# A change to a kernel

A Trainium2 kernel in raw Bass. Each change is traced through the code before it is run; then its result is given, and at the end why.

## The inputs

From the reference program:

~~~python
D_MODEL = 1024
BATCH = 1
SEQ = 512
DEPTH = 1
HEAD_DIM = 64
MIX_WIDTH = D_MODEL
A_WIDTH = MIX_WIDTH // 2
B_WIDTH = MIX_WIDTH - A_WIDTH
A_HEADS = A_WIDTH // HEAD_DIM
B_HEADS = B_WIDTH // (2 * HEAD_DIM)
DIL_PATTERNS = ((128, 1), (512, 4), (2048, 16))
BAND_BLOCK = 128
Q_BLOCK = 128
N_EXPERTS = 32
TOP_K = 4
D_FF = D_MODEL
SWIGLU_LIMIT = 7.0
SWIGLU_ALPHA = 1.702
MOE_BLOCK = 128
RMS_EPS = 1e-6
ATTN_SCALE = HEAD_DIM ** -0.5
IN_SIZES = (A_WIDTH, A_WIDTH, A_WIDTH, B_WIDTH, B_WIDTH, B_WIDTH)
IN_WIDTH = sum(IN_SIZES)
IN_SPLITS = tuple(int(v) for v in np.cumsum(IN_SIZES)[:-1])
CHUNK = 64
EPS = 1e-6
SSM_WIDTH = 512
SSM_GROUP = 16
SSM_GROUPS = SSM_WIDTH // SSM_GROUP
SSM_STATE = 64
DT_MIN = 1e-3
DT_MAX = 1e-1
ATT_HEADS = 8
HEAD_DIM_2 = 128
ATT_WIDTH = ATT_HEADS * HEAD_DIM_2
N_BRANCHES = 2
IN_COLS = SSM_WIDTH + 3 * ATT_WIDTH + ATT_HEADS + N_BRANCHES * D_MODEL
PEER_HEADS = 8
PEER_KEYS = 128
PEER_EXPERTS = PEER_KEYS * PEER_KEYS
PEER_QUERY = 256
def setup_inputs(seed=0):
    out = dict(first_inputs(seed))
    for name, value in second_inputs(seed + 1).items():
        if name != "x":
            out[name + "_2"] = value
    return out
def setup_inputs(seed=0):
    import zlib
    import numpy as np
    out = dict(_drawn_inputs(seed))
    spreads = {}
    factors = {'norm1_g': 2.876,
     'a_q_norm_g': 8.0,
     'a_k_norm_g': 8.0,
     'b_q_norm_g': 5.492,
     'b_k_norm_g': 4.921,
     'lambda_q1': 8.0,
     'lambda_q2': 3.049,
     'diff_norm_g': 4.054,
     'b_router': 4.961,
     'b_gate_up': 8.0,
     'b_down': 8.0,
     'mix_norm_g_2': 6.57,
     'ssm_a_re_2': 64.0,
     'ssm_a_im_2': 37.848,
     'ssm_log_step_2': 38.888,
     'ssm_b_re_2': 51.016,
     'ssm_b_im_2': 50.744,
     'ssm_c_re_2': 49.728,
     'ssm_c_im_2': 51.296,
     'q_norm_g_2': 8.0,
     'k_norm_g_2': 8.0,
     'ffn_norm_g_2': 25.499}
    for name, (base, spread) in spreads.items():
        noise = np.random.default_rng([zlib.crc32(name.encode()), seed]).standard_normal(out[name].shape)
        drawn = base * np.exp(spread * noise) if base else spread * noise
        out[name] = jnp.asarray(drawn.astype(out[name].dtype))
    for name, factor in factors.items():
        out[name] = (out[name] * factor).astype(out[name].dtype)
    return out
~~~

## The kernel

This version passes the check below. Parts that the changes do not touch are left out, as marked.

~~~python
import math
from contextlib import ExitStack
import numpy as np
import concourse.bass as bass
from concourse import mybir
F32 = mybir.dt.float32
BF16 = mybir.dt.bfloat16
F32R = mybir.dt.float32r
I32 = mybir.dt.int32
U32 = mybir.dt.uint32
ALU = mybir.AluOpType
ACT = mybir.ActivationFunctionType
AX = mybir.AxisListType
ds = bass.ds
P = 128
SEQ = 512
TT = SEQ // P
D = 1024
KT = D // P
CH = 512
EPS = 1e-6
# ... lines 22 to 24 left out
NE, TOPK = 32, 4
DFF = 1024
NBLK = (SEQ * TOPK + NE * (P - 1)) // P + 1
SWIGLU_LIMIT, SWIGLU_ALPHA = 7.0, 1.702
SSM_G, SSM_H, SSM_N = 32, 16, 64
PAIRS, PW, SUB = SSM_G // 2, 2 * SSM_H, 4
FH, FHD = 8, 128
# ... lines 32 to 36 left out
        self.sem, self.n, self.i, self.per = sem, 0, None, 0
    def on(self, eng):
        self.eng = eng
        return self
# ... lines 41 to 43 left out
        at = self.n if self.i is None else self.base + self.i * self.per + (self.n - self.base)
        wait(self.eng, self.sem, at)
    def go(self, ins):
        ins.then_inc(self.sem, 1)
        self.n += 1
    def loop(self, i, per):
        self.i, self.per, self.base = i, per, self.n
# ... lines 51 to 58 left out
def emit(nc, t, out, ctx):
    era = []
    def sem(name):
        stack = ctx.enter_context(ExitStack())
        s = stack.enter_context(nc.semaphore(name))
        era.append((stack, s))
        return s
# ... lines 66 to 74 left out
    def sb(stack, name, shape, dt=F32):
        return stack.enter_context(nc.sbuf_tensor(name, shape, dt))
    ps = ctx.enter_context(nc.psum_tensor("ps", [P, 8, CH], F32))
    dve_steps, act_steps, pool_steps = Steps(sem("dve_steps")), Steps(sem("act_steps")), Steps(sem("pool_steps"))
    s_sc, s_ga, s_yg = sem("slots_scattered"), sem("expert_rows_here"), [sem(f"y_rows{k}") for k in range(TT * TOPK)]
    era.clear()
    x_sb = sb(ctx, "x_sb", [P, TT, D])
    ident = sb(ctx, "ident", [P, P])
    ones = sb(ctx, "ones", [P, P])
    tri_before = sb(ctx, "tri_before", [P, P])
    tri_upto = sb(ctx, "tri_upto", [P, P])
    iota_row = sb(ctx, "iota_row", [P, P])
    small = sb(ctx, "small", [P, 64])
    mag_sub = sb(ctx, "mag_sub", [P, PAIRS])
    d_b, d_c, d_turn = (nc.dram_tensor(f"ssm_{x}", [4, P, 1024], F32, kind="Internal").ap() for x in ("b", "c", "turn"))
    y_rows = nc.dram_tensor("y_rows", [NBLK * P, D], F32, kind="Internal").ap()
# ... lines 91 to 175 left out
    def turn(pe, src, s_done, s_taken, kt=KT, banks=(4, 5), at=0, ready=None):
# ... lines 177 to 184 left out
    def turned(act, dst, s_done, s_taken, kt=KT, banks=(4, 5), at=0):
# ... lines 186 to 188 left out
    def turned_high(act, dst, s_done, s_high, kt=KT):
# ... lines 190 to 192 left out
    def turned_low(dve, dst, s_high, s_taken, kt=KT):
# ... lines 194 to 201 left out
    def inverse_root(dve, mean, root, tmp, s_root):
        dve.wait_ge(*s_root)
        dve_steps(dve.reciprocal(root, root))
        dve_steps(dve.tensor_tensor(tmp, root, root, ALU.mult))
        dve_steps(dve.tensor_tensor(tmp, tmp, mean, ALU.mult))
        dve_steps(dve.tensor_scalar(tmp, tmp, -0.5, 1.5, ALU.mult, ALU.add))
        dve_steps(dve.tensor_tensor(mean, root, tmp, ALU.mult))
    def attend(block, name, heads, per, dv, dims, source, scale_of, gain_col, bias_of, make_bias, v_of, o_dst, tens):
        qkn, qT, kT, S, PT, nmin, den = (tens[k] for k in ("qkn", "qT", "kT", "S", "PT", "nmin", "den"))
        RS, RP, RB = 5, 3, 3
# ... lines 212 to 214 left out
        s_nq, s_nk, s_tq, s_tk, s_q, s_k, s_sc, s_s, s_p, s_pt, s_pte, s_pv, s_o = (
            sem(f"{name}_{x}") for x in ("q_normed", "k_normed", "q_turned", "k_turned", "q_here", "k_here", "scores", "shifted", "probs",
                                         "probs_turned", "probs_t_here", "values", "heads"))
# ... lines 218 to 358 left out
    mod = sb(first, "mod", [P, 6 * D])
# ... lines 360 to 372 left out
    stage = ExitStack()
    RING = 3
    BANKS_A = 4
# ... lines 376 to 398 left out
    with nc.Block() as block:
        @block.gpsimd
        def _(pool):
# ... lines 402 to 410 left out
            pool.iota(iota_row[:, :], [[1, P]], base=0, channel_multiplier=0,
                      allow_small_or_imprecise_dtypes=True).then_inc(s_const, 1)
            pool.iota(negdist[:, :], [[1, SEQ]], base=-(SEQ - P), channel_multiplier=-1,
                      allow_small_or_imprecise_dtypes=True).then_inc(s_const, 1)
# ... lines 415 to 628 left out
        def _(pe):
            pe.wait_ge(s_sig, 2)
            for n in range(12):
# ... lines 632 to 634 left out
                for k in range(KT):
                    mm = pe.matmul(ps[:, n % BANKS_A, :], c_rep[:, k, :], wbuf[n % RING][:, k * CH:(k + 1) * CH],
                                   start=(k == 0), stop=(k == KT - 1))
                mm.then_inc(s_mm_a, 1)
                if n == 3:
                    for b in range(8):
# ... lines 641 to 643 left out
                        for x in range(4):
                            pair, c = divmod(4 * b + x, 2)
                            tr = pe.transpose(ps[:, 4 + b % 2, x * P:(x + 1) * P],
                                              b_pow[:, c, pair, :, :].rearrange("p s w -> p (s w)"), ident[:, :])
                        tr.then_inc(s_lbt, 1)
                if n == 6:
                    pe.wait_ge(s_el, 2)
                    pe.wait_ge(s_blh, 8)
                    for b in range(4):
                        for x in range(4):
                            pair = 4 * b + x
                            for c in range(2):
                                mm = pe.matmul(ps[0:PW, 4 + b, x * P:(x + 1) * P], bc_in[:, 0, pair, c, :],
# ... lines 657 to 660 left out
    rms = small[:, 8:12]
    root, tmp = small[:, 12:16], small[:, 16:20]
    def norm_block(name, block, gain, g_src, scale_at, shift_at, hh, hTT, gemm=None, evac=None, weights_moving=True, next_loads=None,
                   keep=None):
        s_ss, s_sq, s_root, s_g, s_h, s_tp, s_tpe, s_tph = (
            sem(f"{name}_{x}") for x in ("sums", "mean", "root", "gain", "h", "turned", "taken", "turned_high"))
# ... lines 667 to 728 left out
    stage = ExitStack()
    hT = [sb(stage, f"hT_{x}", [P, KT, SEQ], F32R) for x in ("high", "low")]
    gain = sb(stage, "gain", [P, D])
# ... lines 732 to 736 left out
    stage = ExitStack()
# ... lines 738 to 747 left out
    tens = dict(qkn=sb(stage, "qkn", [P, 2, 2, TT, P]), qT=sb(stage, "qT", [P, 3, SEQ]), kT=sb(stage, "kT", [P, 3, 2, SEQ]),
                S=sb(stage, "S", [P, 5, SEQ]), PT=sb(stage, "PT", [P, 3, TT, P]), nmin=sb(stage, "nmin", [P, 10]),
# ... lines 750 to 799 left out
        at = kinds[2 * (n // 4) + c] + n % 4 * P
# ... lines 801 to 808 left out
        at = 2 * SEQ + i * HD if i < 8 else 5 * SEQ + (i - 8) // 2 * 2 * HD
# ... lines 810 to 828 left out
    with nc.Block() as block:
# ... lines 830 to 842 left out
        def _(dve):
# ... lines 844 to 849 left out
            mean = small[:, 24:40]
# ... lines 851 to 856 left out
            for m in range(TT):
                dve_steps(dve.tensor_tensor(ob_out[:, m, :, :], ob_out[:, m, :, :],
                                            mean[:, 4 * m:4 * m + 4].unsqueeze(2).to_broadcast([P, 4, P]), ALU.mult))
                dve_steps(dve.tensor_tensor(ob_out[:, m, :, :], ob_out[:, m, :, :],
                                            diff_g.unsqueeze(1).to_broadcast([P, 4, P]), ALU.mult))
    stage.close()
    def out_projection(name, src, w, gate_at, prepare=None, ready=None):
        stage = ExitStack()
        srcT = [sb(stage, f"{name}T_{x}", [P, KT, SEQ], F32R) for x in ("high", "low")]
        scr = sb(stage, f"{name}_scr", [P, CH])
        gemm = Gemm(stage, name, [(1, CH, lambda n: w[0, :, :]), (1, CH, lambda n: w[1, :, :])])
        s_tp, s_tpe, s_tph = (sem(f"{name}_{x}") for x in ("turned", "taken", "turned_high"))
        with nc.Block() as block:
# ... lines 870 to 878 left out
            def _(pe):
                turn(pe, lambda m, k: src[:, m, k * P:(k + 1) * P], s_tp, s_tpe, ready=ready)
                pe.wait_ge(s_tpe, KT)
                gemm.products(pe, lambda c, k, m: srcT[c][:, k, m * P:(m + 1) * P])
            @block.vector
            def _(dve):
                def add(n, i, m, bank):
                    xs = x_sb[:, m, n * CH:(n + 1) * CH]
                    if gate_at is None:
                        dve.tensor_tensor(xs, bank, xs, ALU.add).then_inc(gemm.s_bank, 1)
                    else:
                        dve_steps(dve.tensor_tensor(scr[:, :], bank, mod[:, gate_at + n * CH:gate_at + (n + 1) * CH], ALU.mult))
                        dve.sem_inc(gemm.s_bank, 1)
                        dve_steps(dve.tensor_tensor(xs, xs, scr[:, :], ALU.add))
                dve_steps.on(dve)
                if prepare is not None:
                    prepare(dve)
                turned_low(dve, srcT, s_tph, s_tpe)
                gemm.first(dve, gemm.low)
                gemm.split(dve, gemm.low, add)
        stage.close()
    out_projection("mix", o_mix, t["w_out"], 2 * D)
    att.close()
    moe = ExitStack()
    gate = sb(moe, "gate", [P, TT, TOPK])
    gate_all = sb(moe, "gate_all", [P, TT, NE])
    dest_i = sb(moe, "dest_i", [P, TOPK, TT], I32)
    slot_ids = sb(moe, "slot_ids", [P, NBLK + 1], I32)
# ... lines 907 to 920 stand in the diff
    top_v = sb(route, "top_v", [P, TT, 8])
    top_i = sb(route, "top_i", [P, TT, 8], U32)
    top_f = sb(route, "top_f", [P, TT, TOPK])
    gsum = sb(route, "gsum", [P, TT])
    onehot = sb(route, "onehot", [P, TOPK, TT, NE])
    rtmp4 = sb(route, "rtmp4", [P, TT, NE])
    chosen = sb(route, "chosen", [P, TT, NE])
    count = sb(route, "count", [P, NE])
    nblocks = sb(route, "nblocks", [P, NE])
    ends = sb(route, "ends", [P, NE])
# ... lines 931 to 975 stand in the diff
                    pe.matmul(ps[:, 1, m * NE:(m + 1) * NE], (tri_before if n == m else ones)[:, :], chosen[:, n, :],
                              start=(n == 0), stop=(n == m))
# ... lines 978 to 1055 stand in the diff
    sg = sb(stage, "sg", [P, CH])
    um = sb(stage, "um", [P, CH])
# ... lines 1058 to 1071 stand in the diff
            def gather(j):
                pool.wait_ge(s_xt, j * 2 + 2)
                pool.tensor_copy(cur[:, :], slot_ids[:, ds(j, 1)]).then_inc(s_cur, 1)
                pool.wait_ge(s_cur, 1)
                pool.sem_clear(s_cur)
# ... lines 1077 to 1083 stand in the diff
            pool.wait_ge(s_rowf, 3)
            used = pool.value_load(used_i[0:1, 0:1], min_val=1, max_val=NBLK - 1)
            with pool.Fori(0, NBLK - 1) as j:
                with pool.If(j < used):
                    gather(j + 1)
        @block.sync
# ... lines 1090 to 1107 stand in the diff
                    for n in range(AHEAD, UNITS):
                        load(j, e, n)
                    e = sp.value_load(blk_i[0:1, ds(j + 1, 1)], min_val=0, max_val=NE - 1)
                    for n in range(AHEAD):
                        load(j + 1, e, n)
        @block.tensor
        def _(pe):
            def turn_rows(j):
                pe.wait_ge(s_ga, (j + 1) * 16)
                for half in range(2):
                    for n in range(4):
                        k = half * 4 + n
                        tr = pe.transpose(ps[:, half, n * P:(n + 1) * P], xe[:, k * P:(k + 1) * P], ident[:, :])
# ... lines 1121 to 1127 stand in the diff
                    def unit(n, bank, lhs, half, first, last, between=None):
                        pe.wait_ge(s_wl, j * UNITS + (RAW + n + 1))
                        for k in range(4):
                            if between is not None and k == 2:
                                between()
                            tile = slice(k * P, (k + 1) * P)
                            mm = three(pe, ps[:, bank, :], lhs[0][:, half, tile], lhs[1][:, half, tile],
                                       w_hi[:, n % SPLIT, k * CH:(k + 1) * CH], w_lo[:, n % SPLIT, k * CH:(k + 1) * CH],
                                       first and k == 0, last and k == 3)
                        return mm
                    def gate_up(c):
                        bank = halves[c]
                        unit(2 * c, bank, (xT_hi, xT_lo), 0, True, False).then_inc(s_used, 1)
                        unit(2 * c + 1, bank, (xT_hi, xT_lo), 1, False, False)
                        if c == 0:
                            pe.wait_ge(s_pick, j + 1)
                        pe.matmul(ps[:, bank, :], pick[:, :], b_part[:, bank * CH:(bank + 1) * CH],
                                  start=False, stop=True).then_inc(s_used, 1)
                    def turn_hidden(half):
                        pe.wait_ge(s_act, j * 2 + half + 2)
                        for n in range(4):
                            tr = pe.transpose(ps[:, 4 + half, n * P:(n + 1) * P], hid[:, half, n * P:(n + 1) * P],
                                              ident[:, :])
                        tr.then_inc(s_at, 1)
                    def down(half):
                        pe.wait_ge(s_hl, j * 2 + half + 1)
                        for c in range(2):
                            if half == 0:
                                pe.wait_ge(s_y, j * 2 + c + 1)
                            between = (lambda: turn_hidden(1)) if half == 0 and c == 1 else None
                            unit(8 + 2 * half + c, 6 + c, (hidT_hi, hidT_lo), half, half == 0, half == 1, between).then_inc(s_used, 1)
                    pe.wait_ge(s_xl, j * 2 + 2)
# ... lines 1160 to 1168 left out
        def _(act):
            def high(j, n):
                act.wait_ge(s_raw[n % RAW], (j * 2 + (n // RAW + 1)) * 16)
                act.wait_ge(s_used, j * UNITS + n + 1)
                act.activation(w_hi[:, n % SPLIT, :], w_raw[:, n % RAW, :], ACT.Copy).then_inc(s_wh, 1)
            def rows_high(j):
                for half in range(2):
                    act.wait_ge(s_xt, j * 2 + 2 + half + 1)
# ... lines 1177 to 1182 left out
            def store_before(j):
# ... lines 1184 to 1187 left out
                act.wait_ge(s_y, j * 2 + 2)
                act.dma_start(y_rows[ds((j - 1) * P, P), :], y_sb[:, :]).then_inc(s_st, 16)
            def sigmoid(j, half):
                act.wait_ge(s_gm, j * 2 + half + 1)
                act.activation(sg[:, :], gm[:, :], ACT.Sigmoid, scale=SWIGLU_ALPHA).then_inc(s_sg, 1)
            def hidden_high(j, half):
                act.wait_ge(s_at, j * 2 + half + 1)
                act.activation(hidT_hi[:, half, :], ps[:, 4 + half, :], ACT.Copy).then_inc(s_hh, 1)
            def body(j, first):
                high(j, 3)
                high(j, 4)
                sigmoid(j, 0)
# ... lines 1200 to 1206 left out
                sigmoid(j, 1)
# ... lines 1208 to 1210 left out
                hidden_high(j, 1)
                high(j + 1, 0)
                rows_high(j + 1)
                high(j + 1, 1)
                high(j + 1, 2)
            body(0, True)
            used = act.value_load(used_i[0:1, 0:1], min_val=1, max_val=NBLK - 1)
            with act.Fori(1, NBLK) as j:
                with act.If(j < used):
                    body(j, False)
            store_before(used)
            act.wait_ge(s_st, used * 16 + 16)
            act.sem_inc(s_done, 1)
        @block.vector
        def _(dve):
            def low(j, n):
                dve.wait_ge(s_wh, j * UNITS + n + 1)
                dve.tensor_tensor(w_lo[:, n % SPLIT, :], w_raw[:, n % RAW, :], w_hi[:, n % SPLIT, :].bitcast(F32),
                                  ALU.subtract).then_inc(s_wl, 1)
            def rows_low(j):
                for half in range(2):
                    dve.wait_ge(s_xh, j * 2 + half + 1)
                    dve.tensor_tensor(xT_lo[:, half, :], ps[:, half, :], xT_hi[:, half, :].bitcast(F32),
                                      ALU.subtract).then_inc(s_xl, 1)
            dve_steps.on(dve)
# ... lines 1236 to 1249 stand in the diff
                with dve.If(j < used):
                    def clamp_gate(half):
                        dve.wait_ge(s_act, j * 2 + half + 1)
                        dve.wait_ge(s_used, j * UNITS + (SPLIT + 4 * half + 2))
                        dve.tensor_scalar(gm[:, :], ps[:, half, :], SWIGLU_LIMIT, None, ALU.min).then_inc(s_gm, 1)
                    def gate_times_sigmoid(half):
                        dve.wait_ge(s_sg, j * 2 + half + 1)
                        dve.tensor_tensor(gm[:, :], gm[:, :], sg[:, :], ALU.mult).then_inc(s_es, 1)
                    def hidden(half):
                        dve.wait_ge(s_used, j * UNITS + (SPLIT + 4 * half + 4))
                        dve.tensor_scalar(um[:, :], ps[:, 2 + half, :], SWIGLU_LIMIT, -SWIGLU_LIMIT, ALU.min,
                                          ALU.max).then_inc(s_es, 1)
                        dve.wait_ge(s_es, j * 4 + half * 2 + 2)
                        dve.scalar_tensor_tensor(out=hid[:, half, :], in0=um[:, :], scalar=1.0, in1=gm[:, :],
                                                 op0=ALU.add, op1=ALU.mult).then_inc(s_act, 1)
                    def hidden_low(half):
                        dve.wait_ge(s_hh, j * 2 + half + 1)
                        dve.tensor_tensor(hidT_lo[:, half, :], ps[:, 4 + half, :], hidT_hi[:, half, :].bitcast(F32),
                                          ALU.subtract).then_inc(s_hl, 1)
                    dve.tensor_scalar(pick[:, :], row_f[0:96, :].to_broadcast([96, P]), blk_f[0:96, ds(j, 1)], None,
                                      ALU.is_equal).then_inc(s_pick, 1)
                    low(j, 3)
                    clamp_gate(0)
                    low(j, 4)
                    gate_times_sigmoid(0)
                    low(j, 5)
                    hidden(0)
# ... lines 1277 to 1283 left out
                    hidden(1)
# ... lines 1285 to 1292 left out
    stage = ExitStack()
    yk = sb(stage, "yk", [P, TT * TOPK, D])
    acc = sb(stage, "acc", [P, D])
    b_dn = sb(stage, "b_dn", [NE, D])
    gT = sb(stage, "gT", [NE, SEQ])
    s_bd2, s_gt, s_gte, s_bias = (sem(f"combine_{x}") for x in ("bias_here", "gates_turned", "gates_here", "bias"))
    with nc.Block() as block:
# ... lines 1300 to 1310 left out
        def _(pe):
            for m in range(TT):
                tr = pe.transpose(ps[0:NE, 7, m * P:(m + 1) * P], gate_all[:, m, :], ident[:, :])
# ... lines 1314 to 1316 left out
            for m in range(TT):
                for c in range(2):
                    mm = pe.matmul(ps[:, 2 * m + c, :], gT[:, m * P:(m + 1) * P], b_dn[:, c * CH:(c + 1) * CH],
# ... lines 1320 to 1348 left out
    stage = ExitStack()
    h3T = [sb(stage, f"h3T_{x}", [P, KT, SEQ], F32R) for x in ("high", "low")]
    gain3 = sb(stage, "gain3", [P, D])
    DEEP, UK = 3, 2
    w_raw = sb(stage, "win_raw", [P, DEEP, UK * CH])
# ... lines 1354 to 1369 left out
    for at, kind in enumerate(CHUNKS):
        src = (t["w_ug_2"][0, :, :] if kind == "u" else t["w_f_2"] if kind == "f" else t["w_ug_2"][at - 1, :, :] if kind == "g" else
# ... lines 1372 to 1380 left out
        sem(f"norm3_{x}") for x in ("sums", "mean", "root", "gain", "h", "turned", "taken", "turned_high"))
    s_wld = [sem(f"win_ld{s}") for s in range(DEEP)]
    s_high, s_low, s_used, s_mm, s_bank = (sem(f"win_{x}") for x in ("split_high", "split_low", "used", "mm", "bank"))
    s_tb, s_tt, s_tc = ([sem(f"ssm_{x}_table{s}") for s in range(2)] for x in ("b", "turn", "c"))
    s_u, s_uh, s_v, s_vu, s_z, s_y, s_yh, s_yt, s_yhi, s_ylo, s_gl = (
# ... lines 1386 to 1397 left out
    with nc.Block() as block:
        @block.sync
        def _(sp):
            sp.dma_start(gain3[:, :], t["mix_norm_g_2"].partition_broadcast(P)).then_inc(s_g, 16)
            for x in range(NU):
                if x >= DEEP:
                    sp.wait_ge(s_low, x - DEEP + 1)
                src = units[x][2]
# ... lines 1406 to 1425 left out
        def _(pe):
            def unit(x):
                at, kind, _, ks, width, head, tail = units[x]
# ... lines 1429 to 1432 left out
                for m in range(4):
                    if head and at:
                        pe.wait_ge(s_bank, 4 * (at - 1) + m + 1)
                    for n, k in enumerate(ks):
# ... lines 1437 to 1443 left out
                        mm = three(pe, ps[:, m, 0:width], *l, *r, head and n == 0, tail and k == ks[-1])
# ... lines 1445 to 1448 left out
            def turn_u():
                pe.wait_ge(s_bank, 4)
                for q in range(4):
                    for j in range(4):
                        tr = pe.transpose(ps[:, 4 + q, j * P:(j + 1) * P],
                                          u_rows[:, 4 * q + j, :, :].rearrange("p s w -> p (s w)"), ident[:, :])
                    tr.then_inc(s_u, 1)
            def inputs(q):
# ... lines 1457 to 1460 left out
                for c in range(2):
                    for j in range(4):
                        mm = pe.matmul(ps[:, 4 + c, j * P:(j + 1) * P], tab_b[:, q % 2, j, c, :], u_sub[:, 4 * q + j, :],
                                       start=True, stop=True)
                mm.then_inc(s_v, 1)
            def outputs(q):
# ... lines 1467 to 1470 left out
                for j in range(4):
                    to = ps[:, 6, j * P:(j + 1) * P]
                    pe.matmul(to, u_sub[:, 4 * q + j, :], tab_l[:, q % 2, j, :], start=True, stop=False)
                    for c in range(2):
                        mm = pe.matmul(to, zst[:, q % 2, c, j, 0:P], tab_c[:, q % 2, j, c, :], start=False, stop=c == 1)
                mm.then_inc(s_y, 1)
            def turn_y(q):
# ... lines 1478 to 1480 left out
                for s in range(SUB):
                    tr = pe.transpose(ps[:, 7, s * P:(s + 1) * P], y_rows2[:, s, q * P:(q + 1) * P], ident[:, :])
# ... lines 1483 to 1648 left out
        sem(f"forget_{x}") for x in ("inputs", "consts", "abs", "logs", "cum", "cum_f", "turned", "cum_here", "bias", "bias_here",
                                     "squared", "reduced", "roots", "first"))
    with nc.Block() as block:
# ... lines 1652 to 1712 left out
        def _(pe):
            pe.wait_ge(s_fl, 1)
            for m in range(TT):
                for n in range(m + 1):
                    mm = pe.matmul(ps[:, 0, m * FH:(m + 1) * FH], (tri_upto if n == m else ones)[:, :], f_log[:, n, :],
# ... lines 1718 to 1720 left out
            for m in range(TT):
                tr = pe.transpose(ps[0:FH, 1, m * P:(m + 1) * P], cum_f[:, m, :], ident[:, :])
# ... lines 1723 to 1730 left out
    stage = ExitStack()
    bias_d = sb(stage, "bias_d", [P, 2, TT, P])
    tens = dict(qkn=sb(stage, "fqkn", [P, 2, 2, TT, P]), qT=sb(stage, "fqT", [P, 3, SEQ]), kT=sb(stage, "fkT", [P, 3, 1, SEQ]),
                S=sb(stage, "fS", [P, 5, SEQ]), PT=sb(stage, "fPT", [P, 3, TT, P]), nmin=sb(stage, "fnmin", [P, 10]),
# ... lines 1735 to 1760 left out
    DENSE = (TT - 1) * P
    selT = sb(peer, "selT", [P, 2, 5, P])
    h4_s = sb(peer, "h4_s", [P, D])
    NG = P // GROUP
# ... lines 1765 to 1781 left out
    stage = ExitStack()
# ... lines 1783 to 1790 left out
    stage = ExitStack()
# ... lines 1792 to 1830 left out
    s_hi, s_lo, s_used, s_pa, s_gelu, s_hot, s_dist, s_hota, s_hotp, s_gb, s_gt2, s_gst = (
        sem(f"peer_{x}") for x in ("high", "low", "split_used", "dots", "gelu", "one_hots", "distances", "gated_hots", "pool_hots", "gate_products",
                                   "gates_spread", "gates_stored"))
    s_ast = [sem(f"peer_act_stored{s}") for s in range(NA)]
    s_gin, s_ain = ([sem(f"peer_{x}{s}") for s in range(2)] for x in ("gates_here", "act_here"))
    s_wf, s_wh, s_wl, s_po, s_add, s_outd, s_xb = (
        sem(f"peer_{x}") for x in ("weights", "weights_high", "weights_low", "outputs", "added", "stored", "x_back"))
# ... lines 1838 to 1858 left out
    plan, count, at = [[] for _ in range(2 * NG)], [0] * TT, 0
# ... lines 1860 to 1869 left out
    left, at = 2 * SEL, 0
# ... lines 1871 to 1873 left out
        at, left = at + c, left - c
    assert left == 0
    exp_at, sel_at, scores_at, count = {}, {}, {}, [0] * TT
    for n in range(NG):
        for kind, x, c in plan[n]:
# ... lines 1879 to 1888 left out
    places = [((), (3,), (2, 6), (1, 4, 7))[len(rounds)] for rounds in rounds_in]
# ... lines 1890 to 1916 left out
            def gather(g):
                if g == 0:
                    pool.wait_ge(s_xr, 16)
                    pool.wait_ge(s_sel, SPARSE + 1)
                if g == MIDDLE_AT:
                    pool.wait_ge(s_scr, 4 * TT)
                    pool.wait_ge(s_sel, TT)
                if g == LATE_AT:
                    pool.wait_ge(s_gst, 16 * HALVES)
                if before_of[g] >= 0:
                    pool.wait_ge(s_rd, before_of[g] + 1)
                k = g % SEL
                pool.indirect_dma_start(homes[home_of[g]], None, u_table if g < SEL else v_table,
                                        bass.IndirectOffsetOnAxis(ap=row_id[:, k:k + 1], axis=0)).then_inc(s_row[home_of[g]], 16)
# ... lines 1931 to 1939 left out
            def load(n):
                if n >= 2:
                    sp.wait_ge(s_lo, n - 1)
                sp.dma_start(uv_raw[:, n % 2, :], uv_source(n)).then_inc(s_uv[n % 2], 16)
# ... lines 1944 to 2339 left out
~~~

## The check

Each version is built for the chip and then run in the instruction-level simulator with its race detector on. The run must end, and the outputs must be finite and agree with the reference within bounds. A version can fail by a data race, a semaphore race, a deadlock, NaN or inf, wrong values, a read of memory that it has not written, or a refusal by the build. The simulator fills memory that was never written with NaN and refuses most reads of bytes that still belong to an earlier tile.

## Change 1, to the kernel above

~~~diff
--- before.py
+++ after.py
@@ -907,14 +907,25 @@
     blk_f = sb(moe, "blk_f", [P, NBLK])
     blk_i = sb(moe, "blk_i", [P, NBLK], I32)
     used_i = sb(moe, "used_i", [P, 1], I32)
+    HW = KT // 2 * CH
+    RAW, SPLIT, AHEAD, UNITS = 6, 3, 3, 12
+    w_raw = sb(moe, "w_raw", [P, RAW, HW])
+    b_f = sb(moe, "b_f", [96, 2 * DFF])
+    b_part = sb(moe, "b_part", [96, 2 * DFF], BF16)
+    cur = sb(moe, "cur", [P, 1], I32)
+    xe = sb(moe, "xe", [P, D])
     h_rows = nc.dram_tensor("h_rows", [SEQ, D], F32, kind="Internal").ap()
-    slot_rows = nc.dram_tensor("slot_rows", [P * NBLK, 1], I32, kind="Internal").ap()
+    s_raw = [sem(f"expert_w{r}") for r in range(RAW)]
+    s_bl, s_xt, s_cur = sem("expert_bias_here"), sem("expert_x_turned"), sem("expert_cur")
+    halves = (0, 2, 1, 3)
+    def expert_unit(e, n):
+        if n < 8:
+            return t["w_gate_up"][e, halves[n // 2], :, (n % 2) * HW:(n % 2 + 1) * HW]
+        return t["w_down"][e, n % 2, :, (n // 2 - 4) * HW:(n // 2 - 3) * HW]
     route = ExitStack()
     gain2 = sb(route, "gain2", [P, D])
     h2 = sb(route, "h2", [P, TT, D])
     h2T = sb(route, "h2T", [P, KT, SEQ])
-    with nc.Block() as block:
-        norm_block("norm2", block, gain2, t["norm2_g"], 4 * D, 3 * D, h2, h2T)
     wr = sb(route, "wr", [P, KT * NE])
     br = sb(route, "br", [P, NE])
     logits = sb(route, "logits", [P, TT, NE])
@@ -931,45 +942,65 @@
     starts = sb(route, "starts", [P, NE])
     slot_f = sb(route, "slot_f", [P, TT, NE])
     dest_f = sb(route, "dest_f", [P, TOPK, TT])
-    place_i = sb(route, "place_i", [P, TOPK, TT], I32)
-    place_j = sb(route, "place_j", [P, TOPK, TT], I32)
-    token_i = sb(route, "token_i", [P, TT], I32)
-    zero_i = sb(route, "zero_i", [P, NBLK], I32)
+    place_i = sb(route, "place_i", [P, 2, TOPK, TT], I32)
+    place_f = sb(route, "place_f", [P, 2, TOPK, TT])
+    token_f = sb(route, "token_f", [P, TT])
+    hot_place = sb(route, "hot_place", [P, TOPK, TT, P])
+    hot_block = sb(route, "hot_block", [P, TOPK, TT, NBLK])
     past = sb(route, "past", [P, NBLK, NE])
-    s_rin, s_hst, s_lg, s_gd, s_ge, s_ch, s_pos, s_pl, s_tok, s_zero, s_ids, s_tz = (
-        sem(f"route_{x}") for x in ("inputs", "h_stored", "logits", "gate_diff", "gate_exp", "chosen", "positions", "places",
-                                    "token_ids", "zeroed", "slots_here", "zeros"))
+    s_rin, s_hst, s_lg, s_gd, s_ge, s_ch, s_pos, s_tok, s_ids, s_slots, s_blk, s_hots = (
+        sem(f"route_{x}") for x in ("inputs", "h_stored", "logits", "gate_diff", "gate_exp", "chosen", "positions",
+                                    "token_ids", "slots_here", "slots_counted", "blocks_here", "place_hots"))
+    s_n2g, s_n2ss, s_n2sq, s_n2r, s_n2h, s_n2t, s_n2e = (
+        sem(f"norm2_{x}") for x in ("gain", "sums", "mean", "root", "h", "turned", "taken"))
     with nc.Block() as block:
         @block.sync
         def _(sp):
+            sp.dma_start(gain2[:, :], t["norm2_g"].partition_broadcast(P)).then_inc(s_n2g, 16)
             sp.dma_start(wr[:, :], t["w_router"]).then_inc(s_rin, 16)
             sp.dma_start(br[:, :], t["b_router"].partition_broadcast(P)).then_inc(s_rin, 16)
+            for q in range(3):
+                sp.dma_start(b_f[32 * q:32 * q + 32, :], t["b_gate_up"]).then_inc(s_bl, 16)
+            sp.wait_ge(s_n2h, TT)
             sp.dma_start(h_rows.rearrange("(m p) d -> p m d", p=P), h2[:, :, :]).then_inc(s_hst, 16)
-            sp.wait_ge(s_tz, 1)
-            sp.dma_start(slot_rows.rearrange("(p j) o -> p (j o)", p=P), zero_i[:, :]).then_inc(s_zero, 16)
-            sp.wait_ge(s_hst, 16)
-            sp.wait_ge(s_sc, 16 * TOPK * TT)
-            sp.dma_start(slot_ids[:, 0:NBLK], slot_rows.rearrange("(p j) o -> p (j o)", p=P)).then_inc(s_ids, 16)
-            sp.wait_ge(s_ids, 16)
+            sp.wait_ge(s_blk, 1)
+            e = sp.value_load(blk_i[0:1, 0:1], min_val=0, max_val=NE - 1)
+            for n in range(AHEAD):
+                sp.dma_start(w_raw[:, n, :], expert_unit(e, n)).then_inc(s_raw[n], 16)
         @block.gpsimd
         def _(pool):
-            pool.memset(zero_i[:, :], 0).then_inc(s_tz, 1)
-            pool.iota(token_i[:, :], [[P, TT]], base=0, channel_multiplier=1).then_inc(s_tok, 1)
-            pool.wait_ge(s_tok, 1)
-            pool.wait_ge(s_zero, 16)
-            pool.wait_ge(s_pl, 1)
-            for k in range(TOPK):
-                for m in range(TT):
-                    pool.indirect_dma_start(slot_rows, bass.IndirectOffsetOnAxis(ap=place_i[:, k, m:m + 1], axis=0),
-                                            token_i[:, m:m + 1], None).then_inc(s_sc, 16)
+            pool.iota(token_f[:, :], [[P, TT]], base=0, channel_multiplier=1, allow_small_or_imprecise_dtypes=True)\
+                .then_inc(s_tok, 1)
+            pool.wait_ge(s_hst, 16)
+            pool.wait_ge(s_slots, 1)
+            pool.tensor_copy(cur[:, :], slot_ids[:, 0:1]).then_inc(s_cur, 1)
+            pool.wait_ge(s_cur, 1)
+            pool.sem_clear(s_cur)
+            pool.indirect_dma_start(xe[:, :], None, h_rows,
+                                    bass.IndirectOffsetOnAxis(ap=cur[:, :], axis=0)).then_inc(s_ga, 16)
         @block.tensor
         def _(pe):
-            pe.wait_ge(s_rin, 32)
-            for m in range(TT):
+            def logits_of(m):
+                pe.wait_ge(s_n2e, 2 * m + 2)
                 for k in range(KT):
                     mm = pe.matmul(ps[:, 0, m * NE:(m + 1) * NE], h2T[:, k, m * P:(m + 1) * P], wr[:, k * NE:(k + 1) * NE],
                                    start=(k == 0), stop=(k == KT - 1))
-            mm.then_inc(s_lg, 1)
+                mm.then_inc(s_lg, 1)
+            for m in range(TT):
+                pe.wait_ge(s_n2h, m + 1)
+                for half in range(2):
+                    n = 2 * m + half
+                    if n >= 2:
+                        pe.wait_ge(s_n2e, n - 1)
+                    for x in range(4):
+                        k = 4 * half + x
+                        tr = pe.transpose(ps[:, 4 + n % 2, x * P:(x + 1) * P], h2[:, m, k * P:(k + 1) * P], ident[:, :])
+                    tr.then_inc(s_n2t, 1)
+                if m == 0:
+                    pe.wait_ge(s_rin, 32)
+                else:
+                    logits_of(m - 1)
+            logits_of(TT - 1)
             pe.wait_ge(s_ch, 1)
             for m in range(TT):
                 for n in range(m + 1):
@@ -978,78 +1009,119 @@
             for n in range(TT):
                 mm = pe.matmul(ps[:, 1, TT * NE:(TT + 1) * NE], ones[:, :], chosen[:, n, :], start=(n == 0), stop=(n == TT - 1))
             mm.then_inc(s_pos, 1)
+            for k in range(TOPK):
+                pe.wait_ge(s_hots, k + 1)
+                for m in range(TT):
+                    mm = pe.matmul(ps[:, 2, 0:NBLK], hot_place[:, k, m, :], hot_block[:, k, m, :],
+                                   start=(k == 0 and m == 0), stop=(k == TOPK - 1 and m == TT - 1))
+            mm.then_inc(s_ids, 1)
         @block.scalar
         def _(act):
+            act_steps.on(act)
+            for m in range(2):
+                act_steps(act.activation(h2[:, m, :], x_sb[:, m, :], ACT.Square, accum_out=rms[:, m:m + 1]))
+            act.sem_inc(s_n2ss, 1)
+            act.wait_ge(s_n2sq, 1)
+            act.activation(root, rms, ACT.Sqrt).then_inc(s_n2r, 1)
+            for n in range(2 * TT):
+                m, half = divmod(n, 2)
+                act.wait_ge(s_n2t, n + 1)
+                act.activation(h2T[:, 4 * half:4 * half + 4, m * P:(m + 1) * P],
+                               ps[:, 4 + n % 2, :].rearrange("p (k n) -> p k n", k=4), ACT.Copy).then_inc(s_n2e, 1)
             act.wait_ge(s_gd, 1)
             act.activation(gate[:, :, :], gate[:, :, :], ACT.Exp).then_inc(s_ge, 1)
         @block.vector
         def _(dve):
-            dve_steps.on(dve)
-            dve.wait_ge(s_lg, 1)
-            dve_steps(dve.tensor_tensor(logits[:, :, :], ps[:, 0, 0:TT * NE].rearrange("p (m e) -> p m e", e=NE),
-                                        br[:, :].unsqueeze(1).to_broadcast([P, TT, NE]), ALU.add))
+            st = dve_steps.on(dve)
+            for m in range(2, TT):
+                st.go(dve.scalar_tensor_tensor(out=h2[:, m, :], in0=x_sb[:, m, :], scalar=1.0, in1=x_sb[:, m, :], op0=ALU.mult,
+                                               op1=ALU.mult, accum_out=rms[:, m:m + 1]))
+            dve.wait_ge(s_n2g, 16)
+            st(dve.scalar_tensor_tensor(out=gain2[:, :], in0=mod[:, 4 * D:5 * D], scalar=1.0, in1=gain2[:, :], op0=ALU.add,
+                                        op1=ALU.mult))
+            dve.wait_ge(s_n2ss, 1)
+            st(dve.tensor_scalar(rms, rms, 1.0 / D, EPS, ALU.mult, ALU.add))
+            dve.sem_inc(s_n2sq, 1)
+            inverse_root(dve, rms, root, tmp, (s_n2r, 1))
             for m in range(TT):
-                dve_steps(dve.max(top_v[:, m, :], logits[:, m, :]))
-                dve_steps(dve.max_index(top_i[:, m, :], top_v[:, m, :], logits[:, m, :]))
-            dve_steps(dve.tensor_tensor(gate[:, :, :], top_v[:, :, 0:TOPK], top_v[:, :, 0:1].to_broadcast([P, TT, TOPK]),
-                                        ALU.subtract))
+                st(dve.scalar_tensor_tensor(out=h2[:, m, :], in0=x_sb[:, m, :], scalar=rms[:, m:m + 1], in1=gain2[:, :],
+                                            op0=ALU.mult, op1=ALU.mult))
+                st(dve.tensor_tensor(h2[:, m, :], h2[:, m, :], mod[:, 3 * D:4 * D], ALU.add))
+                dve.sem_inc(s_n2h, 1)
+            dve.wait_ge(s_rin, 32)
+            for m in range(TT):
+                dve.wait_ge(s_lg, m + 1)
+                st(dve.tensor_tensor(logits[:, m, :], ps[:, 0, m * NE:(m + 1) * NE], br[:, :], ALU.add))
+                st(dve.max(top_v[:, m, :], logits[:, m, :]))
+                st.go(dve.max_index(top_i[:, m, :], top_v[:, m, :], logits[:, m, :]))
+            st(dve.tensor_tensor(gate[:, :, :], top_v[:, :, 0:TOPK], top_v[:, :, 0:1].to_broadcast([P, TT, TOPK]),
+                                 ALU.subtract))
             dve.sem_inc(s_gd, 1)
-            dve_steps(dve.tensor_copy(top_f[:, :, :], top_i[:, :, 0:TOPK]))
+            st(dve.tensor_copy(top_f[:, :, :], top_i[:, :, 0:TOPK]))
             for k in range(TOPK):
-                dve_steps(dve.tensor_tensor(onehot[:, k, :, :], iota_row[:, 0:NE].unsqueeze(1).to_broadcast([P, TT, NE]),
-                                            top_f[:, :, k:k + 1].to_broadcast([P, TT, NE]), ALU.is_equal))
-            dve_steps(dve.tensor_tensor(chosen[:, :, :], onehot[:, 0, :, :], onehot[:, 1, :, :], ALU.add))
-            dve_steps(dve.tensor_tensor(chosen[:, :, :], chosen[:, :, :], onehot[:, 2, :, :], ALU.add))
-            dve.tensor_tensor(chosen[:, :, :], chosen[:, :, :], onehot[:, 3, :, :], ALU.add).then_inc(s_ch, 1)
+                st.go(dve.tensor_tensor(onehot[:, k, :, :], iota_row[:, 0:NE].unsqueeze(1).to_broadcast([P, TT, NE]),
+                                        top_f[:, :, k:k + 1].to_broadcast([P, TT, NE]), ALU.is_equal))
+            dve.wait_ge(st.sem, st.n)
+            st.go(dve.tensor_tensor(chosen[:, :, :], onehot[:, 0, :, :], onehot[:, 1, :, :], ALU.add))
+            st(dve.tensor_tensor(rtmp4[:, :, :], onehot[:, 2, :, :], onehot[:, 3, :, :], ALU.add))
+            dve.tensor_tensor(chosen[:, :, :], chosen[:, :, :], rtmp4[:, :, :], ALU.add).then_inc(s_ch, 1)
             dve.wait_ge(s_ge, 1)
-            dve_steps(dve.tensor_reduce(gsum[:, :], gate[:, :, :], AX.X, ALU.add))
-            dve_steps(dve.reciprocal(gsum[:, :], gsum[:, :]))
-            dve_steps(dve.tensor_tensor(gate[:, :, :], gate[:, :, :], gsum[:, :].unsqueeze(2).to_broadcast([P, TT, TOPK]),
-                                        ALU.mult))
+            st(dve.tensor_reduce(gsum[:, :], gate[:, :, :], AX.X, ALU.add))
+            st(dve.reciprocal(gsum[:, :], gsum[:, :]))
+            st(dve.tensor_tensor(gate[:, :, :], gate[:, :, :], gsum[:, :].unsqueeze(2).to_broadcast([P, TT, TOPK]), ALU.mult))
+            dve.wait_ge(s_ch, 1)
             for k in range(TOPK):
                 dst = gate_all if k == 0 else rtmp4
-                dve_steps(dve.tensor_tensor(dst[:, :, :], onehot[:, k, :, :], gate[:, :, k:k + 1].to_broadcast([P, TT, NE]),
-                                            ALU.mult))
+                st(dve.tensor_tensor(dst[:, :, :], onehot[:, k, :, :], gate[:, :, k:k + 1].to_broadcast([P, TT, NE]), ALU.mult))
                 if k:
-                    dve_steps(dve.tensor_tensor(gate_all[:, :, :], gate_all[:, :, :], rtmp4[:, :, :], ALU.add))
+                    st(dve.tensor_tensor(gate_all[:, :, :], gate_all[:, :, :], rtmp4[:, :, :], ALU.add))
             dve.wait_ge(s_pos, 1)
-            dve_steps(dve.tensor_copy(count[:, :], ps[:, 1, TT * NE:(TT + 1) * NE]))
-            dve_steps(dve.tensor_scalar(nblocks[:, :], count[:, :], 0.0, None, ALU.is_gt))
+            st(dve.tensor_copy(count[:, :], ps[:, 1, TT * NE:(TT + 1) * NE]))
+            st(dve.tensor_scalar(nblocks[:, :], count[:, :], 0.0, None, ALU.is_gt))
             for n in range(1, TT):
-                dve_steps(dve.tensor_scalar(starts[:, :], count[:, :], float(n * P), None, ALU.is_gt))
-                dve_steps(dve.tensor_tensor(nblocks[:, :], nblocks[:, :], starts[:, :], ALU.add))
-            dve_steps(dve.tensor_tensor_scan(ends[:, :], ones[:, 0:NE], nblocks[:, :], 0.0, ALU.mult, ALU.add))
-            dve_steps(dve.tensor_tensor(starts[:, :], ends[:, :], nblocks[:, :], ALU.subtract))
-            dve_steps(dve.tensor_scalar(starts[:, :], starts[:, :], float(P), None, ALU.mult))
-            dve_steps(dve.tensor_tensor(slot_f[:, :, :], ps[:, 1, 0:TT * NE].rearrange("p (m e) -> p m e", e=NE),
-                                        starts[:, :].unsqueeze(1).to_broadcast([P, TT, NE]), ALU.add))
+                st(dve.scalar_tensor_tensor(out=nblocks[:, :], in0=count[:, :], scalar=float(n * P), in1=nblocks[:, :],
+                                            op0=ALU.is_gt, op1=ALU.add))
+            st(dve.tensor_tensor_scan(ends[:, :], ones[:, 0:NE], nblocks[:, :], 0.0, ALU.mult, ALU.add))
+            st(dve.tensor_tensor(starts[:, :], ends[:, :], nblocks[:, :], ALU.subtract))
+            st(dve.tensor_scalar(starts[:, :], starts[:, :], float(P), None, ALU.mult))
+            st(dve.tensor_tensor(slot_f[:, :, :], ps[:, 1, 0:TT * NE].rearrange("p (m e) -> p m e", e=NE),
+                                 starts[:, :].unsqueeze(1).to_broadcast([P, TT, NE]), ALU.add))
+            spots = past[:, 0:TOPK * TT, :].rearrange("p (k m) e -> p k m e", k=TOPK)
+            st(dve.tensor_tensor(spots, onehot[:, :, :, :], slot_f[:, :, :].unsqueeze(1).to_broadcast([P, TOPK, TT, NE]), ALU.mult))
+            st(dve.tensor_reduce(dest_f[:, :, :], spots, AX.X, ALU.add))
+            st(dve.tensor_copy(dest_i[:, :, :], dest_f[:, :, :]))
+            st.go(dve.tensor_scalar(place_i[:, 1, :, :], dest_i[:, :, :], 7, None, ALU.arith_shift_right))
+            st(dve.tensor_scalar(place_i[:, 0, :, :], dest_i[:, :, :], P - 1, None, ALU.bitwise_and))
+            st(dve.tensor_copy(place_f[:, :, :, :], place_i[:, :, :, :]))
+            st(dve.tensor_tensor(hot_block[:, :, :, :],
+                                 iota_row[:, 0:NBLK].unsqueeze(1).unsqueeze(1).to_broadcast([P, TOPK, TT, NBLK]),
+                                 place_f[:, 1, :, :].unsqueeze(3).to_broadcast([P, TOPK, TT, NBLK]), ALU.is_equal))
+            dve.wait_ge(s_tok, 1)
+            st(dve.tensor_tensor(hot_block[:, :, :, :], hot_block[:, :, :, :],
+                                 token_f[:, :].unsqueeze(1).unsqueeze(3).to_broadcast([P, TOPK, TT, NBLK]), ALU.mult))
             for k in range(TOPK):
-                dve_steps(dve.tensor_tensor(rtmp4[:, :, :], onehot[:, k, :, :], slot_f[:, :, :], ALU.mult))
-                dve_steps(dve.tensor_reduce(dest_f[:, k, :], rtmp4[:, :, :], AX.X, ALU.add))
-            dve_steps(dve.tensor_copy(dest_i[:, :, :], dest_f[:, :, :]))
-            dve_steps(dve.tensor_scalar(place_j[:, :, :], dest_i[:, :, :], 7, None, ALU.arith_shift_right))
-            dve_steps(dve.tensor_scalar(place_i[:, :, :], dest_i[:, :, :], P - 1, None, ALU.bitwise_and))
-            dve_steps(dve.tensor_scalar(place_i[:, :, :], place_i[:, :, :], float(NBLK), None, ALU.mult))
-            dve_steps(dve.tensor_tensor(place_i[:, :, :], place_i[:, :, :], place_j[:, :, :], ALU.add))
-            dve.sem_inc(s_pl, 1)
-            dve_steps(dve.tensor_tensor(past[:, :, :], iota_row[:, 0:NBLK].unsqueeze(2).to_broadcast([P, NBLK, NE]),
-                                        ends[:, :].unsqueeze(1).to_broadcast([P, NBLK, NE]), ALU.is_ge))
-            dve_steps(dve.tensor_reduce(blk_f[:, :], past[:, :, :], AX.X, ALU.add))
-            dve_steps(dve.tensor_scalar(blk_f[:, :], blk_f[:, :], float(NE - 1), None, ALU.min))
-            dve_steps(dve.tensor_copy(blk_i[:, :], blk_f[:, :]))
-            dve_steps(dve.tensor_copy(used_i[:, :], ends[:, NE - 1:NE]))
+                dve.tensor_tensor(hot_place[:, k, :, :], iota_row[:, :].unsqueeze(1).to_broadcast([P, TT, P]),
+                                  place_f[:, 0, k, :].unsqueeze(2).to_broadcast([P, TT, P]), ALU.is_equal).then_inc(s_hots, 1)
+            st(dve.tensor_tensor(past[:, :, :], iota_row[:, 0:NBLK].unsqueeze(2).to_broadcast([P, NBLK, NE]),
+                                 ends[:, :].unsqueeze(1).to_broadcast([P, NBLK, NE]), ALU.is_ge))
+            dve.wait_ge(s_ids, 1)
+            dve.tensor_copy(slot_ids[:, 0:NBLK], ps[:, 2, 0:NBLK]).then_inc(s_slots, 1)
+            st(dve.tensor_reduce(blk_f[:, :], past[:, :, :], AX.X, ALU.add))
+            st(dve.tensor_scalar(blk_f[:, :], blk_f[:, :], float(NE - 1), None, ALU.min))
+            st(dve.tensor_copy(blk_i[:, :], blk_f[:, :]))
+            dve.sem_inc(s_blk, 1)
+            st.go(dve.tensor_copy(used_i[:, :], ends[:, NE - 1:NE]))
+            dve.wait_ge(s_bl, 48)
+            st(dve.tensor_copy(b_part[:, :], b_f[:, :]))
+            for at in (32, 64):
+                for lo in range(at, 96, 32):
+                    st(dve.tensor_tensor(b_f[lo:lo + 32, :], b_f[lo:lo + 32, :], b_part[lo:lo + 32, :], ALU.subtract))
+                    st(dve.tensor_copy(b_part[lo:lo + 32, :], b_f[lo:lo + 32, :]))
     route.close()
     stage = ExitStack()
-    HW = KT // 2 * CH
-    RAW, SPLIT, AHEAD, UNITS = 6, 3, 3, 12
-    w_raw = sb(stage, "w_raw", [P, RAW, HW])
     w_hi, w_lo = (sb(stage, f"w_{x}", [P, SPLIT, HW], F32R) for x in ("high", "low"))
-    b_f = sb(stage, "b_f", [96, 2 * DFF])
-    b_part = sb(stage, "b_part", [96, 2 * DFF], BF16)
     row_f = sb(stage, "row_f", [P, 1])
     pick = sb(stage, "pick", [96, P], BF16)
-    cur = sb(stage, "cur", [P, 1], I32)
-    xe = sb(stage, "xe", [P, D])
     sb(stage, "room_xT", [P, 432])
     xT_hi, xT_lo = (sb(stage, f"xT_{x}", [P, 2, 4 * P], F32R) for x in ("high", "low"))
     gm = sb(stage, "gm", [P, CH])
@@ -1058,14 +1130,11 @@
     hid = sb(stage, "hid", [P, 2, CH])
     hidT_hi, hidT_lo = (sb(stage, f"hidT_{x}", [P, 2, 4 * P], F32R) for x in ("high", "low"))
     y_sb = sb(stage, "y_sb", [P, D])
-    s_raw = [sem(f"expert_w{r}") for r in range(RAW)]
     s_st, s_done = sem("y_stored"), sem("all_y_stored")
-    (s_bl, s_bp, s_wh, s_wl, s_used, s_xt, s_xh, s_xl, s_gm, s_sg, s_act, s_at, s_hh, s_hl, s_y, s_pick, s_rowf,
-     s_cur, s_es) = (sem(f"expert_{x}") for x in (
-         "bias_here", "bias_parts", "w_high", "w_low", "w_used", "x_turned", "x_high", "x_low",
-         "gate_clamped", "sigmoid", "hidden", "hid_turned", "hid_high", "hid_low", "y_here", "picked", "row_ids", "cur",
-         "steps"))
-    halves = (0, 2, 1, 3)
+    (s_wh, s_wl, s_used, s_xh, s_xl, s_gm, s_sg, s_act, s_at, s_hh, s_hl, s_y, s_pick, s_rowf, s_es) = (
+        sem(f"expert_{x}") for x in (
+            "w_high", "w_low", "w_used", "x_high", "x_low", "gate_clamped", "sigmoid", "hidden", "hid_turned", "hid_high",
+            "hid_low", "y_here", "picked", "row_ids", "steps"))
     with nc.Block() as block:
         @block.gpsimd
         def _(pool):
@@ -1077,7 +1146,6 @@
                 pool.indirect_dma_start(xe[:, :], None, h_rows,
                                         bass.IndirectOffsetOnAxis(ap=cur[:, :], axis=0)).then_inc(s_ga, 16)
             pool.sem_inc(s_xt, 2)
-            gather(0)
             for q in range(3):
                 pool.iota(row_f[32 * q:32 * q + 32, :], [[1, 1]], base=0, channel_multiplier=1,
                           allow_small_or_imprecise_dtypes=True).then_inc(s_rowf, 1)
@@ -1090,18 +1158,9 @@
         def _(sp):
             def load(j, e, n):
                 sp.wait_ge(s_wl, j * UNITS + n + 1)
-                if n < 8:
-                    src = t["w_gate_up"][e, halves[n // 2], :, (n % 2) * HW:(n % 2 + 1) * HW]
-                else:
-                    src = t["w_down"][e, n % 2, :, (n // 2 - 4) * HW:(n // 2 - 3) * HW]
-                sp.dma_start(w_raw[:, n % RAW, :], src).then_inc(s_raw[n % RAW], 16)
+                sp.dma_start(w_raw[:, n % RAW, :], expert_unit(e, n)).then_inc(s_raw[n % RAW], 16)
             sp.sem_inc(s_wl, RAW)
             used = sp.value_load(used_i[0:1, 0:1], min_val=1, max_val=NBLK - 1)
-            e = sp.value_load(blk_i[0:1, 0:1], min_val=0, max_val=NE - 1)
-            for n in range(AHEAD):
-                load(0, e, n)
-            for q in range(3):
-                sp.dma_start(b_f[32 * q:32 * q + 32, :], t["b_gate_up"]).then_inc(s_bl, 16)
             with sp.Fori(0, NBLK - 1) as j:
                 with sp.If(j < used):
                     e = sp.value_load(blk_i[0:1, ds(j, 1)], min_val=0, max_val=NE - 1)
@@ -1121,7 +1180,6 @@
                     tr.then_inc(s_xt, 1)
             pe.sem_inc(s_used, SPLIT)
             turn_rows(0)
-            pe.wait_ge(s_bp, 1)
             used = pe.value_load(used_i[0:1, 0:1], min_val=1, max_val=NBLK - 1)
             with pe.Fori(0, NBLK - 1) as j:
                 with pe.If(j < used):
@@ -1236,14 +1294,7 @@
             for n in range(AHEAD):
                 low(0, n)
             rows_low(0)
-            dve.wait_ge(s_bl, 48)
             dve.wait_ge(s_rowf, 3)
-            dve_steps(dve.tensor_copy(b_part[:, :], b_f[:, :]))
-            for at in (32, 64):
-                for lo in range(at, 96, 32):
-                    dve_steps(dve.tensor_tensor(b_f[lo:lo + 32, :], b_f[lo:lo + 32, :], b_part[lo:lo + 32, :], ALU.subtract))
-                    dve_steps(dve.tensor_copy(b_part[lo:lo + 32, :], b_f[lo:lo + 32, :]))
-            dve.sem_inc(s_bp, 1)
             dve.sem_inc(s_act, 1)
             used = dve.value_load(used_i[0:1, 0:1], min_val=1, max_val=NBLK - 1)
             with dve.Fori(0, NBLK - 1) as j:
~~~

### Trace

1. The diff, hunk by hunk.
 - Setup: `w_raw`, `b_f`, `b_part`, `cur`, `xe`, `s_raw`, `s_bl`, `s_xt`, `s_cur`, `halves` and `expert_unit` move up to `moe`. `slot_rows` goes, and so does the separate `norm_block("norm2", ...)` block.
 - Route tensors: `place_i` gains a dim of 2, and `place_f`, `token_f`, `hot_place`, `hot_block` are new. The semaphore names change.
 - sync: the gain, router and bias loads, the `h2` store, and `w_raw` slots 0..2 after `s_blk`.
 - gpsimd: iota of `token_f`, the first gather into `xe`.
 - tensor: `h2` transposed through banks 4 and 5, `logits_of(m)` in bank 0 with one `s_lg` per m, counts in bank 1, slot ids in bank 2.
 - scalar: squares for m 0..1, root, evacuation to `h2T`.
 - vector: norm, logits per m, routing, one-hots, bias parts.
 - Expert block: `gather(0)`, the first three loads, the bias load and `s_bp` are removed.

2. Space. HW = 4·512 = 2048, so `w_raw` is 6·2048·4 = 48 KiB, now live during the route. NBLK = 6112//128 + 1 = 48. The route tensors are about 4+16+16+8+3+6+2 plus small ones, near 59 KiB. The later stage, with `w_hi` and `w_lo` at 24 KiB each and about 32 KiB more, stands on the same `moe` base and is larger. The route is not the peak.

3. Norm. Scalar writes `rms` columns 0..1 and vector columns 2..3. Vector's `st(...)` on `gain2` comes after both `st.go` squares, and `s_n2ss` covers scalar's two. The wait inside `Steps.__call__` stands in left-out lines; lines 42-44 show it waiting on the count `self.n`. `s_n2sq` precedes Sqrt, and `inverse_root` waits `s_n2r` 1. Scalar's junk squares in `h2` end before vector overwrites them. Ordered.

4. Transposes through banks 4 and 5. n=0 and n=1 go freely; n=2 waits `s_n2e` 1, n=3 waits 2, n=7 waits 6. Each bank is evacuated before reuse. `logits_of(m)` waits 2m+2: 2, 4, 6, 8, the last evacuation of that m. `wr` is covered by `s_rin` 32 before `logits_of(0)`. This closes.

5. Slot ids. For dest = 300, block is 2 and place is 44: `hot_place` has a one at column 44 and `hot_block` holds the token at column 2. The product summed over 16 matmuls in bank 2 gives `ps[44, 2] = token`, and empty slots give 0, the values the old zeroed DRAM buffer gave. The old address `place*48 + block`, read back as `(p j)`, is the same cell. `s_hots` reaches k+1 after `hot_place[k]`, and `hot_block` is finished by then under `st`. `past` is borrowed for `spots` (16 of 48 rows) and rewritten only after the reduce. The new operands have three free dims; `s3s3d3_tt` carries three 3-D patterns. Values and shapes agree.

6. First gather. `s_hst` 16 needs `s_n2h` 4, so `h_rows` is written. `s_slots` covers `slot_ids`. Pool waits and clears its own `s_cur` as the loop does. `s_ga` reaches 16, which `turn_rows(0)` awaits. `gather(1)` waits `s_xt` 4, after the PE has read `xe`. No gap here.

7. Bank 0. The old code raised `s_lg` once, after all four m. The new code raises it inside `logits_of`, and vector does
 `dve.wait_ge(s_lg, m + 1)` then `st(dve.tensor_tensor(logits[:, m, :], ps[:, 0, m * NE:(m + 1) * NE], ...))`.
 Does anything hold the PE off bank 0 while vector reads it? The outputs are columns 0..31, 32..63, 64..95 and 96..127 of one 2 KiB bank, on all 128 partitions. `logits_of(m+1)` waits only on `s_n2e`, raised by scalar's evacuation. No PE wait between `logits_of(0)` and `logits_of(3)` depends on a vector read of bank 0; the next one that does is `s_ch`.

8. The same by trips. Vector raises `s_n2h` to 4 before its first logits read, so the PE's transposes of m=3 and then `logits_of(2)` and `logits_of(3)` follow that same event. Vector meanwhile reads m=0 (needs `s_lg` 1) and m=1 (needs 2). At m=2 it waits for 3, raised by the last matmul of `logits_of(2)`; the PE's next bank-0 writes, `logits_of(3)`, need only `s_n2e` 8, from scalar copies of transposes issued before `logits_of(2)`. The m=2 read and the m=3 writes therefore become eligible at about the same time. m=3 alone is safe, since no PE write to bank 0 follows it in this block. The Trainium skill, on PSUM, says that two engines on one bank and quadrant at once collide even on disjoint columns, raise an error and corrupt the read. Nothing closes this.

9. Removed orderings in the expert block. Before, `pool.sem_inc(s_xt, 2)` came before `gather(0)`, whose `s_ga` let the PE raise `s_xt`. Now `s_ga` is already satisfied, so pool's +2 and the PE's +1, +1 are unordered. Scalar waits for 3. Orders: 2 then 3 by the PE; or 1 then 3 by pool; or 1, 2, 4. In each, at least one PE half is done when 3 is reached, so values hold, but different increments can meet the wait.

10. `s_wl` has the same shape. `sp.sem_inc(s_wl, RAW)` used to precede the loads that led to vector's `low`. Slots 0..2 are now loaded earlier, so vector's +1s start from `s_used` and `s_raw` with no tie to sync's +6. The PE waits for 7: sync's 6 plus one of vector's, in either order. Again the numbers are safe and the meeting increment is ambiguous. This is a semaphore-race candidate, later in the program than step 8.

11. Bias parts. `s_bl` 48 is the full sum of three DMAs, `b_part` is finished under `st` before the block ends, and the PE's removed `s_bp` wait is replaced by the block boundary. `used_i` and `blk_i` are likewise written before the next block loads them; `blk_i` is also guarded by `s_blk` for sync's early load. The next `w_raw` loads begin at slot 3, waiting for 4, which sync's own +6 gives. No fault.

12. Weighing. Arithmetic, space and initialised reads stand up. Two weak points remain: vector reading bank 0 while the PE may still write it (steps 7 and 8), and the mixed increments of `s_xt` and `s_wl` (steps 9 and 10). The first sits in the earlier block, is a real overlap on the bank, and has no wait in its path. The forecast is a race report on PSUM bank 0, with a semaphore race as second choice. Some chance of passing remains if disjoint columns and commuting increments are tolerated.

Verdict before the run: it fails with a data race (chance of passing: 36 in 100).

### Result

The version failed with a data race.

~~~text
PsumBankConflict: PSUM bank conflict (core 0): DVE READ(ps) and the earlier PE WRITE(ps) both use PSUM bank 0, partitions 0-31, and nothing orders them: the earlier instruction is PE instruction #1478 and engine DVE is only synchronized with PE instructions through #1464.
Prior Instruction I-3396 :  PE Matmult out=[dt.float32@ps_set+32:[[4096, 128], [1, 32]]] in=[dt.float32@wr_set+160:[[256, 128], [1, 32]], dt.float32@h2T_set+2688:[[4096, 128], [1, 128]]] start_tensor_calc=False stop_tensor_calc=False tile_size=(128, 128) tile_position=(0, 0) 
Current Instruction I-3534 : DVE TensorTensor wait:S[route_logits]>=1 out=[dt.float32@logits_set:[[128, 128], [1, 32]]] in=[dt.float32@ps_set:[[4096, 128], [1, 32]], dt.float32@br_set:[[32, 128], [1, 32]]] op=AluOpType.add  update:S[dve_steps]++1
~~~

## Trying a fix

Step 7 found this: `ps_set+32` is `logits_of(1)`'s output, k=5 by `wr_set+160`; the DVE's `logits` add for m=0 waits only for `route_logits` 1. Each m needs its own bank. If steps 9 and 10 hold too, both starting increments must precede their first gather and loads.

~~~diff
--- before.py
+++ after.py
@@ -917,5 +917,5 @@
     h_rows = nc.dram_tensor("h_rows", [SEQ, D], F32, kind="Internal").ap()
     s_raw = [sem(f"expert_w{r}") for r in range(RAW)]
-    s_bl, s_xt, s_cur = sem("expert_bias_here"), sem("expert_x_turned"), sem("expert_cur")
+    s_bl, s_xt, s_cur, s_wl = (sem(f"expert_{x}") for x in ("bias_here", "x_turned", "cur", "w_low"))
     halves = (0, 2, 1, 3)
     def expert_unit(e, n):
@@ -965,4 +965,5 @@
             sp.dma_start(h_rows.rearrange("(m p) d -> p m d", p=P), h2[:, :, :]).then_inc(s_hst, 16)
             sp.wait_ge(s_blk, 1)
+            sp.sem_inc(s_wl, RAW)
             e = sp.value_load(blk_i[0:1, 0:1], min_val=0, max_val=NE - 1)
             for n in range(AHEAD):
@@ -974,4 +975,5 @@
             pool.wait_ge(s_hst, 16)
             pool.wait_ge(s_slots, 1)
+            pool.sem_inc(s_xt, 2)
             pool.tensor_copy(cur[:, :], slot_ids[:, 0:1]).then_inc(s_cur, 1)
             pool.wait_ge(s_cur, 1)
@@ -984,5 +986,5 @@
                 pe.wait_ge(s_n2e, 2 * m + 2)
                 for k in range(KT):
-                    mm = pe.matmul(ps[:, 0, m * NE:(m + 1) * NE], h2T[:, k, m * P:(m + 1) * P], wr[:, k * NE:(k + 1) * NE],
+                    mm = pe.matmul(ps[:, m, 0:NE], h2T[:, k, m * P:(m + 1) * P], wr[:, k * NE:(k + 1) * NE],
                                    start=(k == 0), stop=(k == KT - 1))
                 mm.then_inc(s_lg, 1)
@@ -1052,5 +1054,5 @@
             for m in range(TT):
                 dve.wait_ge(s_lg, m + 1)
-                st(dve.tensor_tensor(logits[:, m, :], ps[:, 0, m * NE:(m + 1) * NE], br[:, :], ALU.add))
+                st(dve.tensor_tensor(logits[:, m, :], ps[:, m, 0:NE], br[:, :], ALU.add))
                 st(dve.max(top_v[:, m, :], logits[:, m, :]))
                 st.go(dve.max_index(top_i[:, m, :], top_v[:, m, :], logits[:, m, :]))
@@ -1132,7 +1134,7 @@
     y_sb = sb(stage, "y_sb", [P, D])
     s_st, s_done = sem("y_stored"), sem("all_y_stored")
-    (s_wh, s_wl, s_used, s_xh, s_xl, s_gm, s_sg, s_act, s_at, s_hh, s_hl, s_y, s_pick, s_rowf, s_es) = (
+    (s_wh, s_used, s_xh, s_xl, s_gm, s_sg, s_act, s_at, s_hh, s_hl, s_y, s_pick, s_rowf, s_es) = (
         sem(f"expert_{x}") for x in (
-            "w_high", "w_low", "w_used", "x_high", "x_low", "gate_clamped", "sigmoid", "hidden", "hid_turned", "hid_high",
+            "w_high", "w_used", "x_high", "x_low", "gate_clamped", "sigmoid", "hidden", "hid_turned", "hid_high",
             "hid_low", "y_here", "picked", "row_ids", "steps"))
     with nc.Block() as block:
@@ -1146,5 +1148,4 @@
                 pool.indirect_dma_start(xe[:, :], None, h_rows,
                                         bass.IndirectOffsetOnAxis(ap=cur[:, :], axis=0)).then_inc(s_ga, 16)
-            pool.sem_inc(s_xt, 2)
             for q in range(3):
                 pool.iota(row_f[32 * q:32 * q + 32, :], [[1, 1]], base=0, channel_multiplier=1,
@@ -1160,5 +1161,4 @@
                 sp.wait_ge(s_wl, j * UNITS + n + 1)
                 sp.dma_start(w_raw[:, n % RAW, :], expert_unit(e, n)).then_inc(s_raw[n % RAW], 16)
-            sp.sem_inc(s_wl, RAW)
             used = sp.value_load(used_i[0:1, 0:1], min_val=1, max_val=NBLK - 1)
             with sp.Fori(0, NBLK - 1) as j:
~~~

The logits take banks 0 to 3, apart from transposes in 4 and 5. Counts reuse bank 1 after `s_ch` and slot ids bank 2 after `s_hots`, both after every logits read. The +2 on `s_xt` and the +6 on `s_wl` precede the transfers that start the other increments, with totals unchanged. `s_wl` lives longer by one block; it needs one more semaphore there. Left-out expert lines are the main remaining risk. Chance of passing: 82 in 100.

The patched version passed the check.

The run confirms that banks 0 to 3 remove the conflict on bank 0. The patch cures it and gives up no overlap; the patched version was not run on a chip. "Each m needs its own bank" is too strong: a PE wait for each vector read before the next write to bank 0 would also do. "Must precede" is also too strong: the wait for 3 is met only with pool's +2 and PE's first +1, and the wait for 7 only with sync's +6 and vector's first +1. Before the patch, PE's second +1 on `s_xt` was ordered after neither pool's +2 nor scalar's wait for 3, and vector's second +1 on `s_wl` after neither sync's +6 nor the PE's wait for 7, but neither second +1 can stand in for an increment that the wait needs. By the printed counts the values hold either way.

## Why change 1 failed

The deciding rule is on the Trainium skill's page for PSUM: two engines must not touch one bank and 32-partition quadrant at once, disjoint columns included. Before the change, vector read bank 0 after a single `s_lg` that followed all 32 matmuls.

A chip would be harmed when the two accesses overlap: the page reports error 1004 and wrong data for colliding reads. Whether they overlap here is not run.

The trace in hindsight. Steps 7 and 8 decided it, and both hold. Step 8 worked the pair m=2 against m=3, whereas the simulator reported m=0 against m=1; both lack an ordering. Step 3 misplaces its evidence: lines 41 to 43 are the left-out ones, and the wait on `self.n` is printed at lines 44 and 45; the header of its method is among the lines not shown. Step 1 lists `expert_unit` as moved up, but the diff creates it from the branch inside `load`. Steps 9 and 10 named semaphore doubts on `s_xt` and `s_wl`, and neither holds: each wait needs the same two increments in every order. The failing run stopped on bank 0 and the patched version had moved both increments, so no printed run reports them. Nothing is shown for a chip. The 36 given for passing was too high beside a finding that nothing closed.

To carry over. When one completion signal after a group of matmuls is split into one per part, check that the parts lie in different PSUM banks or in different quadrants of a bank, or that the PE waits for each read before its next write there; disjoint columns of one bank and quadrant do not suffice.
